# Mixer vector stream: the gated output-projection read and the column copy moved earlier in the iteration

A Trainium2 kernel in raw Bass, reviewed for correctness before it was run.

## The reference

~~~python
import math
import jax
import jax.numpy as jnp
from jax import lax
import numpy as np
D_MODEL = 1024
BATCH = 1
SEQ = 2048
DEPTH = 1
DEC_BATCH = 8
DEC_SEQ = 16
PAST_LEN = 1024
CHUNK = 64
N_BAND = 8
A_WIN = N_BAND * CHUNK
D_MIX = D_MODEL
GROUP_W = D_MIX // 4
H_A = 4
DH_A = GROUP_W // H_A
REL_CLIP = 128
H_B = 4
DH_B = GROUP_W // H_B
H_C = 4
P_C = GROUP_W // H_C
G_C = 2
N_C = 128
CONV_C = 4
XBC_W = GROUP_W + 2 * G_C * N_C
G_D = 4
DG_D = GROUP_W // G_D
SPAT = 128
D_FF = ((8 * D_MODEL // 3 + 127) // 128) * 128
CONV_F = 3
IN_SIZES = (GROUP_W, GROUP_W, GROUP_W, GROUP_W, GROUP_W, GROUP_W, GROUP_W, H_B, H_B, GROUP_W, XBC_W, H_C, GROUP_W, GROUP_W)
W_IN_COLS = sum(IN_SIZES)
EPS = 1e-6
NEG = -1e30
kernel_name = 'hybrid_chunk_streaming_encoder_step'
def _split_cols(a, sizes):
    out, start = [], 0
    for s in sizes:
        out.append(a[..., start:start + s])
        start += s
    return out
def _rmsnorm(x, g):
    xf = x.astype(jnp.float32)
    y = xf * lax.rsqrt(jnp.mean(jnp.square(xf), axis=-1, keepdims=True) + EPS)
    return (y * g.astype(jnp.float32)).astype(x.dtype)
def _layernorm(x, g):
    xf = x.astype(jnp.float32)
    mu = jnp.mean(xf, axis=-1, keepdims=True)
    var = jnp.mean(jnp.square(xf - mu), axis=-1, keepdims=True)
    return ((xf - mu) * lax.rsqrt(var + EPS) * g.astype(jnp.float32)).astype(x.dtype)
def _causal_dwconv(x, buf, w, b):
    t = x.shape[1]
    width = w.shape[0]
    xp = jnp.concatenate([buf.astype(x.dtype), x], axis=1)
    y = b + w[0] * xp[:, 0:t]
    for j in range(1, width):
        y = y + w[j] * xp[:, j:j + t]
    return y, xp[:, xp.shape[1] - (width - 1):]
def _to_chunks(a, nc, length):
    return jnp.moveaxis(a.reshape(a.shape[0], nc, length, *a.shape[2:]), 1, 0)
def _from_chunks(a):
    a = jnp.moveaxis(a, 0, 1)
    return a.reshape(a.shape[0], a.shape[1] * a.shape[2], *a.shape[3:])
def _band_attention(q, k, v, k_hist, v_hist, rel_bias):
    bsz, t, h, dh = q.shape
    p = k_hist.shape[1]
    nq = -(-t // CHUNK)
    tp = nq * CHUNK
    pad_new = ((0, 0), (0, tp - t), (0, 0), (0, 0))
    hist_pad = jnp.zeros((bsz, A_WIN - p, h, dh), q.dtype)
    k_all = jnp.concatenate([hist_pad, k_hist.astype(q.dtype), jnp.pad(k, pad_new)], axis=1)
    v_all = jnp.concatenate([hist_pad, v_hist.astype(q.dtype), jnp.pad(v, pad_new)], axis=1)
    slot = jnp.arange(A_WIN + tp)
    valid = (slot >= A_WIN - p) & (slot < A_WIN + t)
    qc = jnp.pad(q, pad_new).reshape(bsz, nq, CHUNK, h, dh)
    kc = k_all.reshape(bsz, nq + N_BAND, CHUNK, h, dh)
    vc = v_all.reshape(bsz, nq + N_BAND, CHUNK, h, dh)
    vm = valid.reshape(nq + N_BAND, CHUNK)
    k_band = jnp.concatenate([kc[:, j:j + nq] for j in range(N_BAND + 1)], axis=2)
    v_band = jnp.concatenate([vc[:, j:j + nq] for j in range(N_BAND + 1)], axis=2)
    m_band = jnp.concatenate([vm[j:j + nq] for j in range(N_BAND + 1)], axis=1)
    band = (N_BAND + 1) * CHUNK
    dist = A_WIN + jnp.arange(CHUNK)[:, None] - jnp.arange(band)[None, :]
    bias = rel_bias.astype(jnp.float32)[:, jnp.clip(dist, -REL_CLIP, REL_CLIP) + REL_CLIP]
    s = jnp.einsum('bnqhd,bnkhd->bnhqk', qc, k_band).astype(jnp.float32) * (dh ** -0.5) + bias
    s = jnp.where(m_band[None, :, None, None, :], s, NEG)
    pr = jax.nn.softmax(s, axis=-1).astype(v.dtype)
    o = jnp.einsum('bnhqk,bnkhd->bnqhd', pr, v_band)
    return o.reshape(bsz, tp, h * dh)[:, :t]
def _mlstm(q, k, v, ig, lf, c0, n0, m0):
    bsz, t, h, d = q.shape
    length = min(t, CHUNK)
    nc = t // length
    causal = jnp.tril(jnp.ones((length, length), dtype=bool))[None, :, :, None]
    def step(carry, inp):
        c, n, m = carry
        qc, kc, vc, ic, fc = inp
        b = jnp.cumsum(fc, axis=1)
        dmat = jnp.where(causal, b[:, :, None] - b[:, None] + ic[:, None], -jnp.inf)
        m_t = jnp.maximum(b + m[:, None], jnp.max(dmat, axis=2))
        wqk = jnp.exp(dmat - m_t[:, :, None]) * jnp.einsum('bthd,bshd->btsh', qc, kc)
        inter = jnp.exp(b + m[:, None] - m_t)
        num = inter[..., None] * jnp.einsum('bthd,bhde->bthe', qc, c) + jnp.einsum('btsh,bshe->bthe', wqk, vc)
        den = inter * jnp.einsum('bthd,bhd->bth', qc, n) + jnp.sum(wqk, axis=2)
        hout = num / jnp.maximum(jnp.abs(den), jnp.exp(-m_t))[..., None]
        m_last = m_t[:, -1]
        decay = jnp.exp(b[:, -1] + m - m_last)
        ws = jnp.exp(b[:, -1:] - b + ic - m_last[:, None])
        c = decay[..., None, None] * c + jnp.einsum('bsh,bshd,bshe->bhde', ws, kc, vc)
        n = decay[..., None] * n + jnp.einsum('bsh,bshd->bhd', ws, kc)
        return (c, n, m_last), hout
    f32 = jnp.float32
    inp = tuple(_to_chunks(a.astype(f32), nc, length) for a in (q, k, v, ig, lf))
    (c, n, m), hs = lax.scan(step, (c0.astype(f32), n0.astype(f32), m0.astype(f32)), inp)
    return _from_chunks(hs), c, n, m
def _ssd(x, dt, a, bm, cm, h0):
    t = x.shape[1]
    length = min(t, CHUNK)
    nc = t // length
    causal = jnp.tril(jnp.ones((length, length), dtype=bool))[None, :, :, None]
    def step(h, inp):
        xc, dtc, bc, cc = inp
        cs = jnp.cumsum(dtc * a, axis=1)
        dec = jnp.exp(jnp.where(causal, cs[:, :, None] - cs[:, None], -jnp.inf))
        cb = jnp.einsum('bthn,bshn->btsh', cc, bc)
        y = jnp.einsum('btsh,bshp->bthp', cb * dec * dtc[:, None], xc) + jnp.exp(cs)[..., None] * jnp.einsum('bthn,bhpn->bthp', cc, h)
        wl = jnp.exp(cs[:, -1:] - cs) * dtc
        h = jnp.exp(cs[:, -1])[..., None, None] * h + jnp.einsum('bsh,bshp,bshn->bhpn', wl, xc, bc)
        return h, y
    f32 = jnp.float32
    inp = tuple(_to_chunks(z.astype(f32), nc, length) for z in (x, dt, bm, cm))
    h, ys = lax.scan(step, h0.astype(f32), inp)
    return _from_chunks(ys), h
def _spatial_gate(u, v, w_s, b_s):
    bsz, t, _ = v.shape
    nk = -(-t // SPAT)
    tp = nk * SPAT
    vp = jnp.pad(v, ((0, 0), (0, tp - t), (0, 0))).reshape(bsz, nk, SPAT, G_D, DG_D)
    wm = w_s * jnp.tril(jnp.ones((SPAT, SPAT), w_s.dtype))
    f = jnp.einsum('gts,bnsgc->bntgc', wm, vp) + b_s.T[:, :, None]
    return u * f.reshape(bsz, tp, GROUP_W)[:, :t]
def _layer(x, c, k_hist, v_hist, b_c, b_n, b_m, c_ssm, c_conv, f_conv,
           w_ada, b_ada, g_mix, g_ffn, w_in, w_out, a_rel_bias,
           b_i_bias, b_f_bias, b_norm_g,
           c_conv_w, c_conv_b, c_dt_bias, c_a_log, c_d_skip, c_norm_g,
           d_norm_g, d_w_s, d_b_s,
           f_w_gate, f_w_up, f_conv_w, f_conv_b, f_w_down):
    bsz, t, _ = x.shape
    dt_x = x.dtype
    mod = jax.nn.silu(c) @ w_ada + b_ada
    sh1, sc1, gt1, sh2, sc2, gt2 = jnp.split(mod[:, None, :], 6, axis=-1)
    h = _rmsnorm(x, g_mix) * (1 + sc1) + sh1
    proj = h @ w_in
    qa, ka, va, qb, kb, vb, ob, ib, fb, zc, xbc, dtc, ud, vd = _split_cols(proj, IN_SIZES)
    qa = qa.reshape(bsz, t, H_A, DH_A)
    ka = ka.reshape(bsz, t, H_A, DH_A)
    va = va.reshape(bsz, t, H_A, DH_A)
    y_a = _band_attention(qa, ka, va, k_hist, v_hist, a_rel_bias).astype(dt_x)
    keep = min(A_WIN, t)
    new_k = ka[:, t - keep:]
    new_v = va[:, t - keep:]
    igate = ib.astype(jnp.float32) + b_i_bias
    logf = jax.nn.log_sigmoid(fb.astype(jnp.float32) + b_f_bias)
    hb, new_bc, new_bn, new_bm = _mlstm(qb.reshape(bsz, t, H_B, DH_B),
                                        kb.reshape(bsz, t, H_B, DH_B) * (DH_B ** -0.5),
                                        vb.reshape(bsz, t, H_B, DH_B), igate, logf, b_c, b_n, b_m)
    hb = _layernorm(hb, b_norm_g.reshape(H_B, DH_B)).reshape(bsz, t, GROUP_W)
    y_b = (jax.nn.sigmoid(ob) * hb).astype(dt_x)
    xbc, new_conv = _causal_dwconv(xbc, c_conv, c_conv_w, c_conv_b)
    xbc = jax.nn.silu(xbc)
    xs, bm, cm = _split_cols(xbc, (GROUP_W, G_C * N_C, G_C * N_C))
    rep = H_C // G_C
    bm = jnp.repeat(bm.reshape(bsz, t, G_C, N_C), rep, axis=2)
    cm = jnp.repeat(cm.reshape(bsz, t, G_C, N_C), rep, axis=2)
    dt = jax.nn.softplus(dtc.astype(jnp.float32) + c_dt_bias)
    a = -jnp.exp(c_a_log.astype(jnp.float32))
    xs = xs.reshape(bsz, t, H_C, P_C)
    yc, new_ssm = _ssd(xs, dt, a, bm, cm, c_ssm)
    yc = (yc + c_d_skip[:, None] * xs).reshape(bsz, t, GROUP_W)
    y_c = _rmsnorm((yc * jax.nn.silu(zc)).astype(dt_x), c_norm_g)
    ud = jax.nn.gelu(ud)
    vd = _layernorm(jax.nn.gelu(vd), d_norm_g)
    y_d = _spatial_gate(ud, vd, d_w_s, d_b_s).astype(dt_x)
    mix = jnp.concatenate([y_a, y_b, y_c, y_d], axis=-1) @ w_out
    x = x + gt1 * mix
    h2 = _rmsnorm(x, g_ffn) * (1 + sc2) + sh2
    g = h2 @ f_w_gate
    u = h2 @ f_w_up
    gconv, new_fconv = _causal_dwconv(g, f_conv, f_conv_w, f_conv_b)
    x = x + gt2 * ((jax.nn.silu(gconv) * u) @ f_w_down)
    return x, (new_k, new_v, new_bc, new_bn, new_bm, new_ssm, new_conv, new_fconv, vd)
def setup_inputs(seed: int = 0) -> dict:
    key = jax.random.key(seed)
    ks = iter(jax.random.split(key, 48))
    f32 = jnp.float32
    def nrm(shape, s=1.0):
        return s * jax.random.normal(next(ks), shape, f32)
    a_cache = min(A_WIN, PAST_LEN)
    dt0 = jnp.exp(jax.random.uniform(next(ks), (DEPTH, H_C), f32, math.log(1e-3), math.log(1e-1)))
    return {
        'x_prompt': nrm((BATCH, SEQ, D_MODEL)),
        'x_sample': nrm((DEC_BATCH, DEC_SEQ, D_MODEL)),
        'c_prompt': nrm((BATCH, D_MODEL)),
        'c_sample': nrm((DEC_BATCH, D_MODEL)),
        'cache_a_k': nrm((DEPTH, DEC_BATCH, a_cache, H_A, DH_A)),
        'cache_a_v': nrm((DEPTH, DEC_BATCH, a_cache, H_A, DH_A)),
        'state_b_c': nrm((DEPTH, DEC_BATCH, H_B, DH_B, DH_B), 0.1),
        'state_b_n': nrm((DEPTH, DEC_BATCH, H_B, DH_B), 0.1),
        'state_b_m': nrm((DEPTH, DEC_BATCH, H_B)),
        'state_c_ssm': nrm((DEPTH, DEC_BATCH, H_C, P_C, N_C), 0.1),
        'state_c_conv': nrm((DEPTH, DEC_BATCH, CONV_C - 1, XBC_W)),
        'state_ffn_conv': nrm((DEPTH, DEC_BATCH, CONV_F - 1, D_FF)),
        'w_ada': nrm((DEPTH, D_MODEL, 6 * D_MODEL), D_MODEL ** -0.5),
        'b_ada': nrm((DEPTH, 6 * D_MODEL), 0.02),
        'g_norm_mix': 1.0 + nrm((DEPTH, D_MODEL), 0.05),
        'g_norm_ffn': 1.0 + nrm((DEPTH, D_MODEL), 0.05),
        'w_in': nrm((DEPTH, D_MODEL, W_IN_COLS), D_MODEL ** -0.5),
        'w_out': nrm((DEPTH, D_MIX, D_MODEL), D_MIX ** -0.5),
        'a_rel_bias': nrm((DEPTH, H_A, 2 * REL_CLIP + 1), 0.1),
        'b_i_bias': nrm((DEPTH, H_B), 0.1),
        'b_f_bias': jnp.linspace(3.0, 6.0, H_B, dtype=f32)[None] + nrm((DEPTH, H_B), 0.1),
        'b_norm_g': 1.0 + nrm((DEPTH, GROUP_W), 0.05),
        'c_conv_w': nrm((DEPTH, CONV_C, XBC_W), CONV_C ** -0.5),
        'c_conv_b': nrm((DEPTH, XBC_W), 0.02),
        'c_dt_bias': dt0 + jnp.log(-jnp.expm1(-dt0)),
        'c_a_log': jnp.log(jax.random.uniform(next(ks), (DEPTH, H_C), f32, 1.0, 16.0)),
        'c_d_skip': 1.0 + nrm((DEPTH, H_C), 0.1),
        'c_norm_g': 1.0 + nrm((DEPTH, GROUP_W), 0.05),
        'd_norm_g': 1.0 + nrm((DEPTH, GROUP_W), 0.05),
        'd_w_s': nrm((DEPTH, G_D, SPAT, SPAT), 0.5 * SPAT ** -0.5),
        'd_b_s': 1.0 + nrm((DEPTH, G_D, SPAT), 0.1),
        'f_w_gate': nrm((DEPTH, D_MODEL, D_FF), D_MODEL ** -0.5),
        'f_w_up': nrm((DEPTH, D_MODEL, D_FF), D_MODEL ** -0.5),
        'f_conv_w': nrm((DEPTH, CONV_F, D_FF), CONV_F ** -0.5),
        'f_conv_b': nrm((DEPTH, D_FF), 0.02),
        'f_w_down': nrm((DEPTH, D_FF, D_MODEL), D_FF ** -0.5),
        'g_final': 1.0 + nrm((D_MODEL,), 0.05),
    }
def reference(x_prompt, x_sample, c_prompt, c_sample,
              cache_a_k, cache_a_v, state_b_c, state_b_n, state_b_m,
              state_c_ssm, state_c_conv, state_ffn_conv,
              w_ada, b_ada, g_norm_mix, g_norm_ffn, w_in, w_out, a_rel_bias,
              b_i_bias, b_f_bias, b_norm_g,
              c_conv_w, c_conv_b, c_dt_bias, c_a_log, c_d_skip, c_norm_g,
              d_norm_g, d_w_s, d_b_s,
              f_w_gate, f_w_up, f_conv_w, f_conv_b, f_w_down, g_final):
    f32 = jnp.float32
    bp = x_prompt.shape[0]
    xp = x_prompt
    xs = x_sample
    p_states = []
    s_states = []
    for l in range(DEPTH):
        params = (w_ada[l], b_ada[l], g_norm_mix[l], g_norm_ffn[l], w_in[l], w_out[l], a_rel_bias[l],
                  b_i_bias[l], b_f_bias[l], b_norm_g[l],
                  c_conv_w[l], c_conv_b[l], c_dt_bias[l], c_a_log[l], c_d_skip[l], c_norm_g[l],
                  d_norm_g[l], d_w_s[l], d_b_s[l],
                  f_w_gate[l], f_w_up[l], f_conv_w[l], f_conv_b[l], f_w_down[l])
        z_hist = jnp.zeros((bp, 0, H_A, DH_A), xp.dtype)
        xp, sp = _layer(xp, c_prompt, z_hist, z_hist,
                        jnp.zeros((bp, H_B, DH_B, DH_B), f32), jnp.zeros((bp, H_B, DH_B), f32),
                        jnp.zeros((bp, H_B), f32), jnp.zeros((bp, H_C, P_C, N_C), f32),
                        jnp.zeros((bp, CONV_C - 1, XBC_W), xp.dtype),
                        jnp.zeros((bp, CONV_F - 1, D_FF), xp.dtype), *params)
        xs, ss = _layer(xs, c_sample, cache_a_k[l], cache_a_v[l], state_b_c[l], state_b_n[l],
                        state_b_m[l], state_c_ssm[l], state_c_conv[l], state_ffn_conv[l], *params)
        p_states.append(sp)
        s_states.append(ss)
    y_prompt = _rmsnorm(xp, g_final)
    y_sample = _rmsnorm(xs, g_final)
    p_a_k = jnp.stack([s[0] for s in p_states])
    p_a_v = jnp.stack([s[1] for s in p_states])
    p_b_c = jnp.stack([s[2] for s in p_states])
    p_b_n = jnp.stack([s[3] for s in p_states])
    p_b_m = jnp.stack([s[4] for s in p_states])
    p_c_ssm = jnp.stack([s[5] for s in p_states])
    p_c_conv = jnp.stack([s[6] for s in p_states])
    p_ffn_conv = jnp.stack([s[7] for s in p_states])
    s_a_k = jnp.stack([s[0] for s in s_states])
    s_a_v = jnp.stack([s[1] for s in s_states])
    s_b_c = jnp.stack([s[2] for s in s_states])
    s_b_n = jnp.stack([s[3] for s in s_states])
    s_b_m = jnp.stack([s[4] for s in s_states])
    s_c_ssm = jnp.stack([s[5] for s in s_states])
    s_c_conv = jnp.stack([s[6] for s in s_states])
    s_ffn_conv = jnp.stack([s[7] for s in s_states])
    s_d_v = jnp.stack([s[8] for s in s_states])
    return (y_prompt, y_sample, p_a_k, p_a_v, p_b_c, p_b_n, p_b_m, p_c_ssm, p_c_conv, p_ffn_conv,
            s_a_k, s_a_v, s_b_c, s_b_n, s_b_m, s_c_ssm, s_c_conv, s_ffn_conv, s_d_v)
_drawn_inputs = setup_inputs
def setup_inputs(seed=0):
    import zlib
    import numpy as np
    out = dict(_drawn_inputs(seed))
    spreads = {}
    factors = {'a_rel_bias': 33.474,
     'b_norm_g': 7.425,
     'c_d_skip': 6.037,
     'c_norm_g': 3.989,
     'f_conv_b': 7.147,
     'cache_a_k': 3.604,
     'cache_a_v': 3.295,
     'd_b_s': 3.953}
    for name, (base, spread) in spreads.items():
        noise = np.random.default_rng([zlib.crc32(name.encode()), seed]).standard_normal(out[name].shape)
        drawn = base * np.exp(spread * noise) if base else spread * noise
        out[name] = jnp.asarray(drawn.astype(out[name].dtype))
    for name, factor in factors.items():
        out[name] = (out[name] * factor).astype(out[name].dtype)
    return out
~~~

## The kernel before

This version passed the check below.

Parts that the change does not touch are left out, as marked.

~~~python
from contextlib import ExitStack
import concourse.bass as bass
from concourse import mybir
F32 = mybir.dt.float32
F32R = mybir.dt.float32r
ALU = mybir.AluOpType
ACT = mybir.ActivationFunctionType
AX = mybir.AxisListType.X
P = 128
D = 1024
KD = D // P
SEQ = 2048
NT = SEQ // P
NB, TS = 8, 16
GW = 256
H, DH = 4, 64
NSTATE = 128
XW = 768
KX = XW // P
WIN = 3340
X0 = 2056
PW = WIN - XW
FF = 2816
KF = FF // P
EPS = 1e-6
NEG = -1e30
HIST = 512
BAND = HIST + P
NPAST = HIST // P
QA, KA, VA, QB, KB, VB, OB, IB, FB, ZC, DT, UD, VD = (
    0, 256, 512, 768, 1024, 1280, 1536, 1792, 1796, 1800, 2056, 2060, 2316)
A0 = IB - 2 * GW
AW = PW - A0
# ... lines 34 to 69 left out
def new_pools(nc, ctx):
    def sb(name, shape, dt=F32):
        return ctx.enter_context(nc.sbuf_tensor(name, list(shape), dt))
    def ps(name, shape, dt=F32):
        return ctx.enter_context(nc.psum_tensor(name, list(shape), dt))
# ... lines 75 to 124 left out
def modulation(nc, sem, A, S, c, const_program, keep, w_in_sb):
    with ExitStack() as ctx:
        sb, ps = new_pools(nc, ctx)
        NS = 1 + NB
        NG = 6 * D // 512
# ... lines 130 to 152 left out
        def _(sp):
# ... lines 154 to 165 left out
            sp.wait_ge(s_gatek, 8)
            sp.dma_start(S["ffn_gate"], keep["ffn_gate"][:]).then_inc(s_gout, 16)
            sp.wait_ge(s_gout, 16)
        @block.scalar
# ... lines 170 to 177 left out
        def _(dve):
# ... lines 179 to 188 left out
            for a, norm in enumerate(("mix", "ffn")):
                nc.vector.tensor_copy(keep[norm + "_shift"][:], cols[:, 2 * a]).then_inc(s_colk, 1)
                nc.vector.tensor_scalar(keep[norm + "_scale"][:], cols[:, 2 * a + 1], 1.0, None, ALU.add
                                        ).then_inc(s_v, 1)
# ... lines 193 to 241 left out
def projection(nc, sem, A, S, c, keep, w_in_sb):
    with ExitStack() as ctx:
# ... lines 244 to 261 left out
        NU = len(groups) + 2
# ... lines 263 to 610 left out
ROWS = 8
R_INTER, R_FLOOR, R_WB, R_CS, R_WC, R_A, R_NCS, R_DT = range(ROWS)
def mixers(nc, sem, A, O, S, c, keep, ya_sample):
    with ExitStack() as ctx:
# ... lines 615 to 634 left out
        ends = [sb(f"ends{j}", [H, 2, NB]) for j in range(2)]
        col = [sb(f"col{j}", [P, ROWS, H]) for j in range(2)]
        qkb = sb("qkb", [DH, 2 * H, P])
        dec_arg = sb("dec_arg", [P, 2 * H, P])
# ... lines 639 to 650 left out
        yt = sb("yt", [P, KD, P])
        prod = sb("prod2", [P, D])
        ss2, rs2_m, rs2 = sb("ss2", [P, 1]), sb("rs2_m", [P, 1]), sb("rs2", [P, 1])
        sc_ps, pr_ps = ps("sc_ps", [P, 1024]), ps("pr_ps", [P, 1024])
        b01, b23 = ps("b01", [P, 1024]), ps("b23", [P, 1024])
        DEC = 512 - 2 * H * NB
        names = """rows_turned qk_turned scores_done cols_turned pv_done bcast_done qkb_turned cb_done qk_done
            xsb_turned nums_done ys_done state_ps_done f_done y_turned out_done h2_turned
            load_done0 load_done1 tile_stored
            gelu_done tap0_done softplus_done xc_done rows_exp prob_done prob_kept gate_tanh qkb_kept dec_exp xsb_kept
            sq_c_done yt_kept sq2_done xn2_done h2_kept
            v1_copied v1w_done xd_done rstd_d_done dec_masked rstd_b_done rstd_c_done rstd_2_done xwl_done skip_done
            qk_kept rows_in conv_done max_done args_done rows_done cols_kept var_done vn_done ya_done dec_ready
            w_done g_done yb_centred yz_done x2_done y_ready states_done probs_turned
            f_read score_read out_read nums_read h2_half load_b0 load_b1
            dve_step act_step pool_step params_loaded w_out_loaded spatial_turned alog_exp setup_dve
            vall_loaded xres_loaded""".split()
        E = {n: sem("m_" + n) for n in names}
        s_load_a, s_load_b = [E["load_done0"], E["load_done1"]], [E["load_b0"], E["load_b1"]]
        s_final, s_final2, s_ones = sem("m_final_stored"), sem("m_sample_stored"), sem("m_ones")
        N_PARAMS = 16
        steps_of = {}
        def engines(scope):
# ... lines 674 to 689 left out
            def blocks(i):
                return (i + 1) if isinstance(i, int) and i < NPAST else NPAST + 1
            def later(t, n=1):
                return not (isinstance(t.i, int) and t.i < n)
            W1 = DH + 1
            heads = "p (h d) -> p h d"
            def tensor_iteration(pe, t1, t2, t3):
                T = nc.tensor
                if t1:
                    p, i = pt_a[t1.parity], t1.i
                    pe.wait_ge(s_load_a[t1.parity], t1.pair * 48 + 48)
                    if later(t1):
                        pe.wait_ge(E["rows_in"], t1.i * 1)
                        if not sample:
                            pe.wait_ge(E["prob_kept"], t1.i * H)
                    if later(t1, 2):
                        pe.wait_ge(E["f_read"], t1.i - 1)
                    for n, at in enumerate((IB, FB, DT)):
                        last = T.transpose(sc_ps[0:H, 640 + n * P:640 + (n + 1) * P], p[:, at - A0:at - A0 + H], c["ident"][:])
                    last.then_inc(E["rows_turned"], 1)
                    if not sample:
                        for a in range(4):
                            last = T.transpose(pr_ps[:, a * P:(a + 1) * P], p[:, a * P:(a + 1) * P], c["ident"][:])
                        last.then_inc(E["qk_turned"], 1)
                        nk = blocks(i)
# ... lines 715 to 740 left out
                def attend(h):
# ... lines 742 to 746 left out
                    if h == 0:
                        pe.wait_ge(E["cols_kept"], t1.done)
                    else:
                        pe.wait_ge(E["prob_kept"], t1.nth(h - 1, H))
                    for m in range(nk):
                        last = T.transpose(pr_ps[:, m * P:(m + 1) * P], prob[h % 2][:, m * P:(m + 1) * P], c["ident"][:])
                    last.then_inc(E["probs_turned"], 1)
                    pe.wait_ge(E["prob_kept"], t1.nth(h, H))
                    if h == 0:
                        pe.wait_ge(E["vall_loaded"], 16)
                        if later(t1):
                            pe.wait_ge(E["ya_done"], t1.i * 1)
                    for m in range(nk):
                        if isinstance(i, int):
                            v = v_all[:, i - (nk - 1) + m, h * DH:(h + 1) * DH]
                        else:
                            v = v_all[:, bass.ds(i + (m - (nk - 1)), 1), h * DH:(h + 1) * DH].rearrange("p o d -> p (o d)")
                        last = T.matmul(pr_ps[:, 768 + h * DH:768 + (h + 1) * DH], prob_t[h % 2][:, m * P:(m + 1) * P], v,
                                        start=(m == 0), stop=(m == nk - 1))
                    last.then_inc(E["pv_done"], 1)
# ... lines 767 to 769 left out
                if t3:
                    pe.wait_ge(E["w_out_loaded"], 16)
                    for half in range(2):
                        for k in range(KD):
                            last = T.matmul(b23[:, half * 512:(half + 1) * 512], yt[:, k, :],
                                            w_out[:, k, half * 512:(half + 1) * 512], start=(k == 0), stop=(k == KD - 1))
                    last.then_inc(E["out_done"], 1)
                if t2:
                    pe.wait_ge(E["qkb_kept"], t2.done)
# ... lines 779 to 783 left out
                if t1:
                    pe.wait_ge(E["rows_done"], t1.done)
                    for r in range(ROWS):
                        last = T.matmul(pr_ps[:, 640 + r * H:640 + (r + 1) * H], row[:, r, :], c["ident"][0:H, 0:H],
                                        start=True, stop=True)
                    last.then_inc(E["cols_turned"], 1)
                if t2:
                    if t3:
                        pe.wait_ge(E["out_read"], t3.done)
                    pe.wait_ge(E["xc_done"], t2.done)
                    for g in range(2):
                        last = T.matmul(b23[:, g * P:(g + 1) * P], xc[t2.parity][:, 2 + g, :], xc[t2.parity][:, 4 + g, :],
                                        start=True, stop=True)
                    if not sample:
                        T.matmul(b23[:, DEC:DEC + 2 * H], c["ones"][0:H, :], ends[t2.parity][:, :, 0:H], start=True, stop=True)
                    for n, rows in enumerate((DH, P)):
                        for h in range(H if sample else 0):
                            at = DEC + (n * H + h) * batch
                            last = T.matmul(b23[0:rows, at:at + batch], c["pick"][:, h, 0:rows], ends[t2.parity][:, n, 0:batch],
                                            start=True, stop=True)
                    for h in range(H):
                        last = T.matmul(b23[:, 512 + h * P:512 + (h + 1) * P], qkb[:, H + h, :], qkb[:, h, :], start=True, stop=True)
                    last.then_inc(E["qk_done"], 1)
                attend(0)
# ... lines 808 to 813 left out
                if t3:
                    pe.wait_ge(E["xn2_done"], t3.done)
                    for k in range(4):
                        last = T.transpose(b01[:, 512 + k * P:512 + (k + 1) * P], prod[:, k * P:(k + 1) * P], c["ident"][:])
                    last.then_inc(E["h2_turned"], 1)
                attend(2)
                if t3:
                    pe.wait_ge(E["h2_half"], t3.nth(0, 2))
                    for k in range(4):
                        last = T.transpose(b01[:, 512 + k * P:512 + (k + 1) * P], prod[:, (4 + k) * P:(5 + k) * P], c["ident"][:])
                    last.then_inc(E["h2_turned"], 1)
                if t2:
                    pe.wait_ge(E["g_done"], t2.done)
                    pe.wait_ge(E["v1_copied"], t2.done)
                    pe.wait_ge(E["xsb_kept"], t2.done)
                    if later(t2):
                        pe.wait_ge(E["states_done"], t2.i * 1)
                    for h in range(H):
                        last = T.matmul(b01[:, h * W1:(h + 1) * W1], wt[:, h, :], v1[:, h, :], start=True, stop=True)
                    if not sample:
                        for h in range(H):
                            last = T.matmul(b23[:, h * W1:(h + 1) * W1], qkb[:, h, :], cst[:, h, :], start=True, stop=True)
                        last.then_inc(E["nums_done"], 1)
                    else:
# ... lines 838 to 853 left out
                    for h in range(H):
                        last = T.matmul(b23[:, 512 + h * DH:512 + (h + 1) * DH], gt[:, h, :], xdt[:, h, :], start=True,
                                        stop=True)
                    if not sample:
                        for h in range(H):
                            last = T.matmul(b23[:, 768 + h * DH:768 + (h + 1) * DH], xc[t2.parity][:, 4 + h // 2, :],
                                            hst[:, h, :], start=True, stop=True)
                    last.then_inc(E["ys_done"], 1)
                attend(3)
                if t2:
                    kb = KB - QB
                    if not sample:
# ... lines 866 to 876 left out
                        for h in range(H):
                            last = T.matmul(b23[:, h * DH:(h + 1) * DH], xs_b[:, GW + h // 2 * P:GW + (h // 2 + 1) * P],
                                            xwl[:, h, :], start=True, stop=True)
                        last.then_inc(E["state_ps_done"], 1)
# ... lines 881 to 903 left out
            def scalar_iteration(act, step, t1, t2, t3):
                a = nc.scalar
                if t3:
                    act.wait_ge(E["y_turned"], t3.done)
                    if later(t3):
                        act.wait_ge(E["tile_stored"], t3.i * 32)
                    a.activation(yt[:], b01[:].rearrange("p (k t) -> p k t", k=KD), ACT.Copy).then_inc(E["yt_kept"], 1)
# ... lines 911 to 925 left out
                def probs(h):
                    if not t1 or sample:
                        return
                    act.wait_ge(E["max_done"], t1.nth(h, H))
                    if h == 0 and later(t1):
                        act.wait_ge(E["ya_done"], t1.i * 1)
                    a.activation(prob[h % 2][:, 0:w], score[h % 2][:, 0:w], ACT.Exp, bias=nmax[:, h:h + 1],
                                 accum_out=total[:, h:h + 1]).then_inc(E["prob_done"], 1)
                def keep_probs(h):
# ... lines 935 to 937 left out
                    if h >= 2:
                        act.wait_ge(E["pv_done"], t1.nth(h - 2, H))
                    elif later(t1):
                        act.wait_ge(E["pv_done"], t1.i * H + (h - 1))
                    a.activation(prob_t[h % 2][:, 0:w], pr_ps[:, 0:w], ACT.Copy).then_inc(E["prob_kept"], 1)
                probs(0)
                if t1:
                    p, uv, sz = pt_a[t1.parity], uvs[t1.parity], szs[t1.parity]
                    act.wait_ge(s_load_a[t1.parity], t1.pair * 48 + 48)
                    if later(t1, 2):
                        act.wait_ge(E["y_ready"], t1.i - 1)
                    step(a.activation(uv[:], p[:, UD - A0:UD - A0 + 2 * GW], ACT.Gelu_apprx_tanh))
                    a.activation(sz[:], p[:, ZC - A0:ZC - A0 + GW], ACT.Silu).then_inc(E["gelu_done"], 1)
                    if sample:
                        act.wait_ge(scope["xt_loaded"], 16 * scope["xt_dmas"])
                    if later(t1):
                        act.wait_ge(E["xc_done"], t1.i * 1)
                    for k in range(KX):
# ... lines 956 to 958 left out
                    act.wait_ge(E["conv_done"], t1.done)
                    if later(t1, 2):
                        act.wait_ge(E["ys_done"], t1.i - 1)
                    a.activation(xc[t1.parity][:], acc[:], ACT.Silu).then_inc(E["xc_done"], 1)
# ... lines 963 to 967 left out
                if t3:
                    act.wait_ge(E["x2_done"], t3.done)
                    a.activation(prod[:], xr[:], ACT.Square, accum_out=ss2[:]).then_inc(E["sq2_done"], 1)
                keep_probs(1)
                if t3:
                    act.wait_ge(E["rstd_2_done"], t3.done)
                    a.activation(prod[:], xr[:], ACT.Copy, scale=rs2[:, 0:1]).then_inc(E["xn2_done"], 1)
                probs(2)
                if t2:
                    act.wait_ge(E["xsb_turned"], t2.done)
                    if later(t2) and not sample:
                        act.wait_ge(E["state_ps_done"], t2.i * 1)
                    a.activation(xs_b[:], b01[:, 0:512], ACT.Copy).then_inc(E["xsb_kept"], 1)
                    act.wait_ge(s_load_b[t2.parity], t2.pair * 16 + 16)
                    if later(t2):
                        act.wait_ge(E["y_ready"], t2.i * 1)
                    a.activation(to[:], pt_b[t2.parity][:, OB - QB:OB - QB + GW], ACT.Tanh, scale=0.5
                                 ).then_inc(E["gate_tanh"], 1)
                def keep_h2(half):
                    if not t3 or sample:
                        return
                    act.wait_ge(E["h2_turned"], t3.nth(half, 2))
                    for k in range(4):
                        kk = half * 4 + k
                        ins = a.activation(yt[:, kk, :], b01[:, 512 + k * P:512 + (k + 1) * P], ACT.Identity,
                                           scale=keep["ffn_scale"][:, kk, 0:1], bias=keep["ffn_shift"][:, kk, 0:1])
                    ins.then_inc(E["h2_half"], 1)
                keep_h2(0)
# ... lines 996 to 1003 left out
            def pool_iteration(pool, step, t1, t2, t3):
# ... lines 1005 to 1011 left out
                if t2:
                    cl = col[t2.parity]
                    pool.wait_ge(s_load_b[t2.parity], t2.pair * 16 + 16)
                    pool.wait_ge(E["cols_kept"], t2.done)
                    if later(t2):
                        pool.wait_ge(E["ys_done"], t2.i * 1)
                        if not sample:
# ... lines 1019 to 1033 left out
                if t2:
                    pool.wait_ge(E["xsb_kept"], t2.done)
                    if later(t2):
                        pool.wait_ge(E["sq_c_done"], t2.i * 1)
                    xs = xs_b[:, 0:GW].rearrange(heads, h=H)
# ... lines 1039 to 1045 left out
            def vector_iteration(dve, step, t1, t2, t3):
                v = nc.vector
                if t1:
# ... lines 1049 to 1053 left out
                    if not sample:
                        dve.wait_ge(E["qk_turned"], t1.done)
                        qk = pr_ps[:, 0:512].rearrange("p (a t) -> p a t", a=4)
                        v.tensor_copy(q_z[0:64, 0:4:2, :], qk[0:64, 0:2, :]).then_inc(E["qk_kept"], 1)
                        v.tensor_copy(q_z[64:128, 1:4:2, :], qk[64:128, 0:2, :]).then_inc(E["qk_kept"], 1)
# ... lines 1059 to 1085 left out
                    step(v.tensor_tensor(row[:, R_A, :], ig[:], nb[:], ALU.add))
                    step.settle()
                    for n, (lo, hi) in enumerate(segments):
                        ins = v.tensor_tensor_scan(mx[:, lo:hi], row[:, R_A, lo:hi], row[:, R_A, lo:hi], m0[:, n:n + 1],
                                                   ALU.max, ALU.max)
                    step(v.tensor_copy(bcj[:, 1, :], arg[:, 3, :]))
                    step.settle()
                    step(v.tensor_scalar(row[:, R_NCS, :], arg[:, 3, :], -1.0, None, ALU.mult))
                    step(v.tensor_tensor(arg[:, 1, :], nb[:], mx[:], ALU.subtract))
                    step(v.tensor_scalar(bcj[:, 0, :], mx[:], -1.0, None, ALU.mult))
                    if not sample:
                        step(v.tensor_scalar(arg[:, 0, :], mx[:], m0[:, 0:1], -1.0, ALU.subtract, ALU.mult))
                        step(v.tensor_scalar(arg[:, 2, :], row[:, R_A, :], mx[:, P - 1:P], None, ALU.subtract))
                        step(v.tensor_scalar(arg[:, 4, :], arg[:, 3, :], arg[:, 3, P - 1:P], -1.0, ALU.subtract, ALU.mult))
                        step.settle()
                        v.tensor_tensor(m0[:], mx[:, P - 1:P], nb[:, P - 1:P], ALU.subtract).then_inc(E["args_done"], 1)
                    else:
                        def streams(ap):
                            return ap.rearrange("h (b t) -> h b t", b=NB)
                        step(v.tensor_tensor(streams(arg[:, 0, :]), spread(m0[:], 2, TS), streams(mx[:]), ALU.subtract))
                        step(v.tensor_tensor(streams(arg[:, 2, :]), streams(row[:, R_A, :]), spread(mx[:, TS - 1:P:TS], 2, TS),
                                             ALU.subtract))
                        step(v.tensor_tensor(streams(arg[:, 4, :]), spread(arg[:, 3, TS - 1:P:TS], 2, TS),
                                             streams(arg[:, 3, :]), ALU.subtract))
                        step.settle()
                        v.tensor_tensor(m0[:], mx[:, TS - 1:P:TS], nb[:, TS - 1:P:TS], ALU.subtract).then_inc(E["args_done"], 1)
                scores(0)
                if t1:
                    dve.wait_ge(E["tap0_done"], t1.done)
                    for tap in range(1, 4):
                        for k in range(KX):
                            ins = v.scalar_tensor_tensor(chan(acc, k), x_view(t1, tap)[:, k], taps_c[:, tap, k:k + 1],
                                                         chan(acc, k), ALU.mult, ALU.add)
                        if tap < 3:
                            step(ins)
                            step.settle()
                    ins.then_inc(E["conv_done"], 1)
                    dve.wait_ge(E["rows_exp"], t1.done)
                    for n, r in enumerate((R_INTER, R_CS)):
                        if sample:
                            step(v.tensor_copy(ends[t1.parity][:, n, :], row[:, r, TS - 1:P:TS]))
                        else:
                            step(v.tensor_scalar(ends[t1.parity][:, n, 0:H], c["ident"][0:H, 0:H], row[:, r, P - 1:P], None,
                                                 ALU.mult))
                    v.tensor_tensor(row[:, R_WC, :], row[:, R_WC, :], row[:, R_DT, :], ALU.mult).then_inc(E["rows_done"], 1)
                if t2:
                    dve.wait_ge(E["cols_kept"], t2.done)
                    dve.wait_ge(E["bcast_done"], t2.done)
                    if later(t2):
                        dve.wait_ge(E["g_done"], t2.i * 1)
                    for n, r in enumerate((R_A, R_NCS)):
                        for h in range(H):
                            at = n * 512 + h * P
                            ins = v.tensor_scalar(dec_arg[:, n * H + h, :], b01[:, at:at + P], col[t2.parity][:, r, h:h + 1], 0.0,
                                                  ALU.add, ALU.min)
                    ins.then_inc(E["dec_ready"], 1)
                if t2:
                    step(v.bn_stats(stats[:], uvs[t2.parity][:, GW:2 * GW]))
                if t3:
                    dve.wait_ge(E["out_done"], t3.done)
                    dve.wait_ge(E["xres_loaded"], t3.i * 16 + 16)
                    if later(t3):
                        dve.wait_ge(E["h2_turned"], t3.i * 2)
                    v.tensor_tensor(prod[:], b23[:], keep["mix_gate"][:, 1 if sample else 0, :], ALU.mult
                                    ).then_inc(E["out_read"], 1)
                    dve.wait_ge(E["out_read"], t3.done)
                    v.tensor_tensor(xr[:], xr[:], prod[:], ALU.add).then_inc(E["x2_done"], 1)
                elif t2:
                    step.settle()
                if t2:
                    v.bn_aggr(mv[:], stats[:]).then_inc(E["var_done"], 1)
                if t3 and sample:
                    for half in range(2):
                        ks = slice(half * 4, half * 4 + 4)
                        dve.wait_ge(E["h2_turned"], t3.nth(half, 2))
                        h2 = yt[:, ks, :].rearrange("p k (b t) -> p k b t", b=NB)
                        step(v.tensor_tensor(h2, b01[:, 512:1024].rearrange("p (k b t) -> p k b t", k=4, b=NB),
                                             spread(keep["ffn_scale"][:, ks, 1:], 3, TS), ALU.mult))
                        step.settle()
                        v.tensor_tensor(h2, h2, spread(keep["ffn_shift"][:, ks, 1:], 3, TS), ALU.add
                                        ).then_inc(E["h2_half"], 1)
                if t1:
                    dve.wait_ge(E["cols_turned"], t1.done)
                    v.tensor_copy(col[t1.parity][:], pr_ps[:, 640:640 + ROWS * H].rearrange("p (r h) -> p r h", r=ROWS)
                                  ).then_inc(E["cols_kept"], 1)
                scores(1)
                scores(2)
                if t2:
                    uv, sz, cl, yj = uvs[t2.parity], szs[t2.parity], col[t2.parity], y[t2.parity]
                    dve.wait_ge(E["rstd_d_done"], t2.done)
                    if later(t2):
                        dve.wait_ge(E["f_done"], t2.i * 1)
                    step(v.tensor_scalar(vn[:], uv[:, GW:2 * GW], mv[:, 0:1], rs_d[:, 0:1], ALU.subtract, ALU.mult))
                    step.settle()
                    v.tensor_tensor(vn[:], vn[:], gd[:], ALU.mult).then_inc(E["vn_done"], 1)
                    dve.wait_ge(E["dec_masked"], t2.done)
                    dve.wait_ge(E["qk_done"], t2.done)
                    step(v.scalar_tensor_tensor(wt[:], b23[:, 512:1024].rearrange("p (h t) -> p h t", h=H), DH ** -0.5,
                                                dec_arg[:, 0:H, :], ALU.mult, ALU.mult))
                    for grp in range(2):
                        ins = v.tensor_tensor(gt[:, 2 * grp:2 * grp + 2, :], spread(b23[:, grp * P:(grp + 1) * P], 1, 2),
                                              dec_arg[:, H + 2 * grp:H + 2 * grp + 2, :], ALU.mult)
                    ins.then_inc(E["g_done"], 1)
                def mixer_d():
                    dve.wait_ge(E["f_done"], t2.done)
                    v.tensor_tensor(fd, sc_ps[:, 640:640 + GW].rearrange(heads, h=H),
                                    spread(scope["bs"][:], 2, DH), ALU.add).then_inc(E["f_read"], 1)
                    dve.wait_ge(E["f_read"], t2.done)
                    step(v.tensor_tensor(yj[:, 3 * GW:4 * GW].rearrange(heads, h=H), fd,
                                         uv[:, 0:GW].rearrange(heads, h=H), ALU.mult))
                scores(3)
                if t2:
                    if not sample:
                        dve.wait_ge(E["nums_done"], t2.done)
                        step(v.tensor_tensor(nums[:], b23[:, 0:H * W1].rearrange("p (h e) -> p h e", h=H),
                                             spread(cl[:, R_INTER, :], 2, W1), ALU.mult))
                    else:
                        wide = scope["wide"]
                        for h in range(H):
                            dve.wait_ge(scope["n2_done"], h + 1)
                            for half in range(2):
                                ins = v.tensor_tensor(wide[:, 4 * half:4 * half + 4, :],
                                                      sc_ps[:, half * 512:half * 512 + 4 * W1].rearrange("p (b e) -> p b e", b=4),
                                                      spread(c["stream"][:, 4 * half:4 * half + 4], 2, W1), ALU.mult)
                            ins.then_inc(scope["n2_used"], 1)
                            dve.wait_ge(scope["n2_used"], h + 1)
                            step(v.tensor_reduce(nums[:, h, :], wide[:].rearrange("p b e -> p e b"), AX, ALU.add))
                            step.settle()
                        step(v.tensor_tensor(nums[:], nums[:], spread(cl[:, R_INTER, :], 2, W1), ALU.mult))
                    step.settle()
# ... lines 1216 to 1240 left out
                    if not sample:
                        step(v.tensor_tensor(yz3, b23[:, 768:1024].rearrange(heads, h=H),
                                             spread(cl[:, R_CS, :], 2, DH), ALU.mult))
                    else:
# ... lines 1245 to 1252 left out
                    step.settle()
                    step(v.tensor_tensor(yz[:], yz[:], b23[:, 512:768], ALU.add))
                    dve.wait_ge(E["skip_done"], t2.done)
                    step.settle()
# ... lines 1257 to 1267 left out
                if t1 and not sample:
                    dve.wait_ge(E["pv_done"], t1.nth(H - 1, H))
                    if later(t1, 2):
                        dve.wait_ge(E["y_turned"], t1.i - 1)
                    step(v.reciprocal(inv[:], total[:]))
                    step.settle()
                    v.tensor_tensor(y[t1.parity][:, 0:GW].rearrange(heads, h=H),
                                    pr_ps[:, 768:1024].rearrange(heads, h=H), spread(inv[:], 2, DH), ALU.mult
                                    ).then_inc(E["ya_done"], 1)
                elif t1:
                    step(v.tensor_copy(y[t1.parity][:, 0:GW], ya_sample[:]))
                if t2:
                    if not sample:
                        dve.wait_ge(E["state_ps_done"], t2.done)
                        step(v.tensor_tensor(cst[:], cst[:], spread(b23[0:DH, DEC:DEC + H], 2, W1), ALU.mult))
                        step(v.tensor_tensor(hst[:], hst[:], spread(b23[:, DEC + H:DEC + 2 * H], 2, DH), ALU.mult))
                        step.settle()
                        step(v.scalar_tensor_tensor(cst[:, :, 0:DH], b01[0:DH, 512:768].rearrange(heads, h=H),
                                                    DH ** -0.5, cst[:, :, 0:DH], ALU.mult, ALU.add))
                        step(v.scalar_tensor_tensor(cst[:, :, DH], b01[0:DH, 768:768 + H], DH ** -0.5, cst[:, :, DH],
                                                    ALU.mult, ALU.add))
                        v.tensor_tensor(hst[:], hst[:], b23[:, 0:256].rearrange("p (h e) -> p h e", h=H), ALU.add
                                        ).then_inc(E["states_done"], 1)
                    else:
# ... lines 1292 to 1304 left out
                        for n in range(2 * H):
                            h = n % H
                            if n < H:
                                dec = spread(b23[0:DH, DEC + h * NB:DEC + (h + 1) * NB], 2, W1)
                                step(v.tensor_tensor(cst[:, h], cst[:, h], dec, ALU.mult))
                                dve.wait_ge(scope["n2_done"], 2 * H + n + 1)
# ... lines 1311 to 1318 left out
                            else:
                                dec = spread(b23[:, DEC + (H + h) * NB:DEC + (H + h + 1) * NB], 2, DH)
                                step(v.tensor_tensor(hst[:, h], hst[:, h], dec, ALU.mult))
                                dve.wait_ge(scope["n2_done"], 2 * H + n + 1)
# ... lines 1323 to 1374 left out
        with ExitStack() as pctx:
# ... lines 1376 to 1384 left out
            band, cst, hst, m0 = (scope[n] for n in ("band", "cst", "hst", "m0"))
            ssm_out = prod[0:DH, 0:512]
            tensor_iteration, scalar_iteration, pool_iteration, vector_iteration = engines(scope)
            block = pctx.enter_context(nc.Block())
            @block.sync
            def _(sp):
# ... lines 1391 to 1397 left out
                def load_x(i):
                    sp.dma_start(xr[:], A["x_prompt"][0, bass.ds(i * P, P), :]).then_inc(E["xres_loaded"], 16)
                params = [(row_par[:, n:n + 1], A[name].rearrange("a h -> h a"))
                          for n, name in enumerate(("b_i_bias", "b_f_bias", "c_dt_bias", "c_a_log"))]
# ... lines 1402 to 1465 left out
            def _(pe):
# ... lines 1467 to 1473 left out
                for h in range(H):
                    last = nc.tensor.transpose(pr_ps[0:DH, h * P:(h + 1) * P], hst[:, h, :], c["ident"][:])
                last.then_inc(E["spatial_turned"], 1)
            @block.scalar
# ... lines 1478 to 1493 left out
            def _(dve):
# ... lines 1495 to 1511 left out
                dve.wait_ge(E["spatial_turned"], 2)
                v.tensor_copy(ssm_out, pr_ps[0:DH, 0:512]).then_inc(ready, 1)
                steps_of["dve"] = step
        with ExitStack() as sctx:
# ... lines 1516 to 1532 left out
            def _(sp):
# ... lines 1534 to 1549 left out
                sp.dma_start(pt_b[0][:], S["proj"][SEQ:SEQ + P, QB:IB]).then_inc(s_load_b[0], 16)
                sp.dma_start(xr[:], A["x_sample"].rearrange("b t d -> (b t) d")).then_inc(E["xres_loaded"], 16)
                for k in range(KX):
                    view = xt[0][:].rearrange("p (k b t) -> p k b t", k=KX, b=NB)[:, k]
# ... lines 1554 to 1574 left out
            def _(pe):
# ... lines 1576 to 1590 left out
                for b in range(NB):
                    if b >= 2:
                        pe.wait_ge(s_k, 5 + b - 1)
                    for h in range(H):
                        last = nc.tensor.transpose(pr_ps[0:DH, b % 2 * 512 + h * P:b % 2 * 512 + (h + 1) * P],
                                                   hst[:, h, b, :], c["ident"][:])
                    last.then_inc(s_t, 1)
# ... lines 1598 to 1604 left out
            def _(dve):
# ... lines 1606 to 1617 left out
                for b in range(NB):
                    dve.wait_ge(s_t, 6 + b)
                    v.tensor_copy(ssm[:, b * H:(b + 1) * H, :],
                                  pr_ps[0:DH, b % 2 * 512:b % 2 * 512 + 512].rearrange("p (h n) -> p h n", h=H)
                                  ).then_inc(s_k, 1)
def feed_forward(nc, sem, A, O, S, c, keep):
    with ExitStack() as ctx:
# ... lines 1625 to 1627 left out
        NSP, MAXT, HALF = len(spans), 768, 384
        NCH, NPASS = 2, 2
        TP = HALF // P
        LAST = NSP - 1
# ... lines 1632 to 1643 left out
        ffn_gate = sb("ffn_gate_in", [P, 2, D])
        y, prod = sb("y", [P, D]), [sb(f"prod{j}", [P, D]) for j in range(2)]
        g_fin = sb("g_fin", [P, D])
        ss, mean, rstd = sb("ff_ss", [P, 2]), sb("ff_mean", [P, 2]), sb("ff_rstd", [P, 2])
# ... lines 1648 to 1670 left out
        SLOT = KF + NPASS * KF // 2
# ... lines 1672 to 1846 left out
        def _(act):
# ... lines 1848 to 1881 left out
            def squares(i):
                act.wait_ge(s_x3, i + 1)
                a_.activation(prod[i % 2][:], xr[i % 2][:], ACT.Square, accum_out=ss[:, i % 2:i % 2 + 1]).then_inc(s_ss, 1)
            def tile_part(k, tiles):
                if 1 <= k <= len(tiles):
# ... lines 1887 to 1931 left out
        def _(dve):
# ... lines 1933 to 1990 left out
            def residual(i):
                dve.wait_ge(s_read, i + 1)
                dve.wait_ge(s_xr[i % 2], 16 * (i // 2 + 1))
                v.tensor_tensor(xr[i % 2][:], xr[i % 2][:], prod[i % 2][:], ALU.add).then_inc(s_x3, 1)
            def finish(i):
                dve.wait_ge(s_rstd, i + 1)
# ... lines 1997 to 2023 left out
            for s in range(NSP):
# ... lines 2025 to 2030 left out
                PER = 2 * (4 + (s > 0) + 2 * (s == LAST))
# ... lines 2032 to 2062 left out
def kernel_body(nc, A, O):
    with ExitStack() as ctx:
        sb, _ = new_pools(nc, ctx)
        sem = Semaphores(nc)
        S = {name: nc.dram_tensor("scratch_" + name, shape, F32, kind="Internal").ap() for name, shape in {
# ... lines 2068 to 2087 left out
class Semaphores:
# ... lines 2089 to 2094 left out
    def __call__(self, name):
        assert name not in self.made, name
        self.made[name] = self.nc.alloc_semaphore(name=name)
# ... lines 2098 to 2101 left out
_INS = ["x_prompt", "x_sample", "c_prompt", "c_sample", "cache_a_k", "cache_a_v", "state_b_c", "state_b_n", "state_b_m",
# ... lines 2103 to 2105 left out
_OUTS = {
# ... lines 2107 to 2111 left out
def kernel(**inputs):
# ... lines 2113 to 2117 left out
    for name in _INS:
# ... lines 2119 to 2123 left out
        A[name] = nc.dram_tensor(f"in_{name}", a.shape, F32, kind="ExternalInput").ap()
    O = {name: nc.dram_tensor(f"out_{name}", shape, F32, kind="ExternalOutput").ap() for name, shape in _OUTS.items()}
# ... lines 2126 to 2129 left out
~~~

## The change

The change reorders VectorE work in the three-stage mixer pipeline so that TensorE waits less. The gated read of the output projection out of `b23` (`out_read`) now runs before the decay arguments of tile t2, which frees `b23` sooner for the qk matmuls. The copy of the turned row statistics (`cols_kept`) moves ahead of the `bn_stats` and residual work, so `attend(0)` can start sooner. The residual add stays in place, where its `out_read` wait should by then cost nothing.

~~~diff
--- before.py
+++ after.py
@@ -1127,8 +1127,15 @@
                         else:
                             step(v.tensor_scalar(ends[t1.parity][:, n, 0:H], c["ident"][0:H, 0:H], row[:, r, P - 1:P], None,
                                                  ALU.mult))
                     v.tensor_tensor(row[:, R_WC, :], row[:, R_WC, :], row[:, R_DT, :], ALU.mult).then_inc(E["rows_done"], 1)
+                if t3:
+                    dve.wait_ge(E["out_done"], t3.done)
+                    dve.wait_ge(E["xres_loaded"], t3.i * 16 + 16)
+                    if later(t3):
+                        dve.wait_ge(E["h2_turned"], t3.i * 2)
+                    v.tensor_tensor(prod[:], b23[:], keep["mix_gate"][:, 1 if sample else 0, :], ALU.mult
+                                    ).then_inc(E["out_read"], 1)
                 if t2:
                     dve.wait_ge(E["cols_kept"], t2.done)
                     dve.wait_ge(E["bcast_done"], t2.done)
                     if later(t2):
@@ -1138,17 +1145,15 @@
                             at = n * 512 + h * P
                             ins = v.tensor_scalar(dec_arg[:, n * H + h, :], b01[:, at:at + P], col[t2.parity][:, r, h:h + 1], 0.0,
                                                   ALU.add, ALU.min)
                     ins.then_inc(E["dec_ready"], 1)
+                if t1:
+                    dve.wait_ge(E["cols_turned"], t1.done)
+                    v.tensor_copy(col[t1.parity][:], pr_ps[:, 640:640 + ROWS * H].rearrange("p (r h) -> p r h", r=ROWS)
+                                  ).then_inc(E["cols_kept"], 1)
                 if t2:
                     step(v.bn_stats(stats[:], uvs[t2.parity][:, GW:2 * GW]))
                 if t3:
-                    dve.wait_ge(E["out_done"], t3.done)
-                    dve.wait_ge(E["xres_loaded"], t3.i * 16 + 16)
-                    if later(t3):
-                        dve.wait_ge(E["h2_turned"], t3.i * 2)
-                    v.tensor_tensor(prod[:], b23[:], keep["mix_gate"][:, 1 if sample else 0, :], ALU.mult
-                                    ).then_inc(E["out_read"], 1)
                     dve.wait_ge(E["out_read"], t3.done)
                     v.tensor_tensor(xr[:], xr[:], prod[:], ALU.add).then_inc(E["x2_done"], 1)
                 elif t2:
                     step.settle()
@@ -1163,12 +1168,8 @@
                                              spread(keep["ffn_scale"][:, ks, 1:], 3, TS), ALU.mult))
                         step.settle()
                         v.tensor_tensor(h2, h2, spread(keep["ffn_shift"][:, ks, 1:], 3, TS), ALU.add
                                         ).then_inc(E["h2_half"], 1)
-                if t1:
-                    dve.wait_ge(E["cols_turned"], t1.done)
-                    v.tensor_copy(col[t1.parity][:], pr_ps[:, 640:640 + ROWS * H].rearrange("p (r h) -> p r h", r=ROWS)
-                                  ).then_inc(E["cols_kept"], 1)
                 scores(1)
                 scores(2)
                 if t2:
                     uv, sz, cl, yj = uvs[t2.parity], szs[t2.parity], col[t2.parity], y[t2.parity]
~~~

## The check

The check is the build for the chip, then a run in the instruction-level simulator with its race detector on. The run must end, and the outputs must be finite and agree with the reference within bounds. The ways it can end:

A. it passes
B. a data race: two accesses to the same memory (SBUF, PSUM or DRAM) that nothing orders, a PSUM bank conflict among them
C. a semaphore race: a wait that different increments can meet, or an increment or clear that is not ordered with a wait and can change what the wait sees
D. deadlock or hang: instructions wait on each other for ever, whether the build finds the cycle, the simulator stops, or the run times out
E. NaN or inf turns up in an output or on the way
F. wrong values: finite, but they differ from the reference by more than the check allows
G. a read of memory that was never written or still holds another tile's data, or an access out of bounds
H. the build refuses the kernel: no space, an operand or instruction that the hardware rules do not allow, or a check of the builder such as low-precision accumulation
I. the chip stops the program with an error

## The review, before the run

Riskiest first: same-engine dependencies on VectorE that were closed by a wait whose producer has now moved.

**`stats`, `bn_stats` to `bn_aggr`.** This place deserves the least trust.
- The old order with t2 and t3 both present was `step(v.bn_stats(stats[:], ...))`, the `prod` multiply incrementing `out_read`, `dve.wait_ge(E["out_read"], t3.done)`, the `xr` add, then `v.bn_aggr(mv[:], stats[:])`.
- The multiply followed `bn_stats` on an in-order engine, so its completion also proved that `stats` was written. That is why the settle sits in `elif t2: step.settle()` and runs only without t3.
- The new order is multiply (`out_read`), eight decay ops, column copy, `bn_stats`, `wait_ge(out_read, t3.done)`, `xr` add, `bn_aggr`.
- At the first full trip (t1=2, t2=1, t3=0) the wait is for the multiply issued before `bn_stats`. It says nothing about `bn_stats`.
- `step()` increments `dve_step` for `bn_stats`, but nothing waits on it before `bn_aggr`. The `xr` add only increments `x2_done`, which VectorE does not wait on here.
- So the write and read of `stats` are ordered only by program order, on every prompt trip with t2 and t3.

The Trainium skill's VectorE page says that the drain between two vector ops does not make a same-engine read-after-write safe. It also reports that one intervening op hid the effect in measurement, and the `xr` add is such an op. That is timing, not a semaphore edge. The kernel never relies on it: the conv taps settle although six ops separate dependent accesses, and `cst` settles across the `hst` multiply. A race detector that needs those settles should report this pair.

**`prod` and `xr`.** The `prod` write to the `xr` add is still closed by the `out_read` wait. Reuse of `prod` against TensorE's transposes is held by `h2_turned >= t3.i*2`, which moved along with the multiply. `xres_loaded` moved too and still precedes the add. Safe.

**`b23`.** `out_done` precedes the read. TensorE waits `out_read >= t3.done` before the qk matmuls overwrite the banks. The read only happens earlier. Safe.

**`pr_ps` columns 640:672.** The copy waits for `cols_turned >= t1.done`. `attend(0)` waits for `cols_kept >= t1.done` before writing `pr_ps`, and ScalarE's `keep_probs` comes after that. No bank conflict found.

**`col[parity]`.** The copy writes t1's parity, while the decay ops just before it read t2's. Readers of the same parity belong to the previous trip. GpSimd's visible uses there appear to be closed by VectorE's waits on `skip_done` and `state_ps_done`, though part of that code is not shown.

**`dec_arg`.** It still waits for `cols_kept`, `bcast_done` and `g_done` under the same counts. Running after the multiply adds no hazard.

**Deadlock.** The shown TensorE code issues `out_done` and then `cols_turned`. The latter needs `rows_done`, which VectorE has already signalled, and `qkb_kept` from ScalarE. Nothing visible there needs this trip's `x2_done`, `var_done` or `cols_kept`. `dec_ready` still precedes `x2_done`. No cycle found.

**Semaphore counts.** Each moved instruction keeps one increment per tile: `out_read` one, `cols_kept` one. No wait value changed, and VectorE alone raises both, in its own order, so no ambiguous wait appears on them.

**Sample tile.** With a single tile the stages do not coincide, so t2 alone takes `step.settle()`. The sample path is unaffected.

**Shapes, space, numerics.** No operand, allocation or formula changed. If the simulator executed in order without checking, the values would be unchanged.

Chances: A 8%, B 84%, C 2%, D 2%, E 0.5%, F 2%, G 1%, H 0.3%, I 0.2%.

Forecast: B.

## The result

The version failed with a data race.

~~~text
RaceCondition: Single-core race (core 0)
READ(stats) without proper synchronization with prior op WRITE(stats) which is DVE instruction #435, but this READ is only synchronized with DVE instructions through #425.
Prior Instruction I-4579 : DVE BNStats out=[dt.float32@stats_set:[[6, 128], [1, 6]]] in=[dt.float32@uv1_set+256:[[512, 128], [1, 256]]]  update:S[m_dve_step]++1
Current Instruction I-4582 : DVE BNStatsAggregate out=[dt.float32@mv_set:[[2, 128], [1, 2]]] in=[dt.float32@stats_set:[[6, 128], [1, 6]]]  update:S[m_var_done]++1
~~~

## The repair

A later version passed the same check. Against the failing version:

~~~diff
--- before.py
+++ after.py
@@ -1122,18 +1122,20 @@
                     ins.then_inc(E["conv_done"], 1)
                     dve.wait_ge(E["rows_exp"], t1.done)
                     for n, r in enumerate((R_INTER, R_CS)):
                         if sample:
                             step(v.tensor_copy(ends[t1.parity][:, n, :], row[:, r, TS - 1:P:TS]))
                         else:
                             step(v.tensor_scalar(ends[t1.parity][:, n, 0:H], c["ident"][0:H, 0:H], row[:, r, P - 1:P], None,
                                                  ALU.mult))
                     v.tensor_tensor(row[:, R_WC, :], row[:, R_WC, :], row[:, R_DT, :], ALU.mult).then_inc(E["rows_done"], 1)
+                if t2:
+                    step(v.bn_stats(stats[:], uvs[t2.parity][:, GW:2 * GW]))
                 if t3:
                     dve.wait_ge(E["out_done"], t3.done)
                     dve.wait_ge(E["xres_loaded"], t3.i * 16 + 16)
                     if later(t3):
                         dve.wait_ge(E["h2_turned"], t3.i * 2)
                     v.tensor_tensor(prod[:], b23[:], keep["mix_gate"][:, 1 if sample else 0, :], ALU.mult
                                     ).then_inc(E["out_read"], 1)
                 if t2:
                     dve.wait_ge(E["cols_kept"], t2.done)
@@ -1144,20 +1146,18 @@
                         for h in range(H):
                             at = n * 512 + h * P
                             ins = v.tensor_scalar(dec_arg[:, n * H + h, :], b01[:, at:at + P], col[t2.parity][:, r, h:h + 1], 0.0,
                                                   ALU.add, ALU.min)
                     ins.then_inc(E["dec_ready"], 1)
                 if t1:
                     dve.wait_ge(E["cols_turned"], t1.done)
                     v.tensor_copy(col[t1.parity][:], pr_ps[:, 640:640 + ROWS * H].rearrange("p (r h) -> p r h", r=ROWS)
                                   ).then_inc(E["cols_kept"], 1)
-                if t2:
-                    step(v.bn_stats(stats[:], uvs[t2.parity][:, GW:2 * GW]))
                 if t3:
                     dve.wait_ge(E["out_read"], t3.done)
                     v.tensor_tensor(xr[:], xr[:], prod[:], ALU.add).then_inc(E["x2_done"], 1)
                 elif t2:
                     step.settle()
                 if t2:
                     v.bn_aggr(mv[:], stats[:]).then_inc(E["var_done"], 1)
                 if t3 and sample:
                     for half in range(2):
~~~

## Which parts matter

Each of these was run through the same check:

- only the part of the repair at lines 1131 to 1131 (from `if t3:`) of the failing version: failed with a data race ("RaceCondition: Single-core race (core 0) / WRITE(stats) without proper synchronization with prior op WRITE(stats) which is DVE instruction #331, but this WRITE is only synchronized with DVE instructions through #330. / Prior Instruction I-4411 : DVE BNStats out=[dt.float32@stats_set:[[6, 128], [1, 6]]] in=[dt.float32@uv0_set+256:[[512, 128], [1, 256]]]  update:S[m_dve_step]++1")
- only the part of the repair at lines 1153 to 1154 (from `if t2:`) of the failing version: read memory that it had not written, or went out of bounds ("RuntimeError: Attempt to read data for sbuf tensor stats (id: 92) accessed memory that's potentially conflicting with /   - k_t (line 72, ")

## Why

**Cause.** The change moved the multiply that reads `b23` and increments `out_read` above `step(v.bn_stats(stats[:], ...))`. The wait on it, `dve.wait_ge(E["out_read"], t3.done)`, stayed below.

Before the change, when t2 and t3 were both present, VectorE ran `bn_stats`, the multiply, the wait, the `xr` add and `bn_aggr`. The multiply came after `bn_stats` on an in-order engine, so its increment also proved that `stats` was written. That wait was the only edge from `bn_stats` to `bn_aggr`, because `step.settle()` stands under `elif t2:` and is skipped whenever t3 is present.

After the change the same wait, with the same value, is met by a multiply older than `bn_stats`. The increment that `step()` puts on `dve_step` for `bn_stats` is not waited on before `bn_aggr`. The `xr` add increments `x2_done`, on which VectorE does not wait here.

**The tool's numbers.** With t1, t2 and t3 present, and counting only engine instructions, the code gives:
- the multiply is taken as #425, the last op that the message calls ordered;
- the decay ops, `2 * H` = 8 of them, are #426 to #433;
- the column copy is #434;
- `bn_stats` is #435.

That matches the message: the prior write is #435, and the read is synchronized only through #425. The operand `uv1_set` fits t2=1 with t3=0, the first trip that has both, if parity is the tile number modulo 2. The definition of parity is not among the printed lines.

**The repair.** It moves `bn_stats` in front of the multiply and deletes it from its later place. Completion of the multiply then again implies completion of `bn_stats`, so the existing `out_read` wait covers `bn_aggr`. A trip with t2 and no t3 still takes `step.settle()`. This restores a real ordering by a semaphore and is a cure; it does not merely silence the detector.

**The two halves were run alone.**
- With only the insertion, `stats` is written twice per t2 trip. The tool reports a write after a write: the first is #331, and the second is ordered only through #330. The numbers fit a trip without t3. There #330 would be the op that increments `rows_done`, directly before the inserted `bn_stats`. TensorE waits for `rows_done` before it increments `cols_turned`, and VectorE waits for `cols_turned` before the column copy. That wait therefore proves everything through #330 and nothing about #331.
- With only the deletion, this `bn_stats` is gone, and the tool refuses a read of `stats` as potentially conflicting with `k_t`; the check counts this as memory not written or out of bounds.

Both halves are needed, as the two ends of one move.

**Not involved.** The early column copy, the early multiply and the decay ops after it are all kept in the version that passed. With `bn_stats` in front of the early multiply, the check passed.

**Not settled.** Making the `step.settle()` before `bn_aggr` run with t3 as well should also close the race; this was not run. The runs do not show what values the failing version would have produced.

## On a chip

The Trainium skill's page on VectorE says that the drain after a vector op does not make a same-engine read-after-write safe, so the missing wait is a real gap. The same page reports that one intervening vector op removed the stale reads it measured, and the `xr` add stands between `bn_stats` and `bn_aggr`, so harm may never appear. That pair of instructions is not among the cases measured there, and nothing shown settles it.

## The review in hindsight

The review forecast B and named the pair of instructions that the tool reported. The deciding step was to write out VectorE's old and new order side by side and ask what the unchanged wait still proved: "the wait is for the multiply issued before `bn_stats`", followed by "It says nothing about `bn_stats`."

It also saw that `step.settle()` under `elif t2:` does not run when t3 is present, and that the intervening `xr` add is no semaphore edge. It judged how strict the detector is from settles already in the kernel, such as those between conv taps. The trip it named, t1=2, t2=1, t3=0, fits the `uv1_set` operand in the message.

Its clearance of the other moved lines agrees with the repaired version, which keeps them and passed. The one slip seen is a count that the argument does not need: with `KX` equal to 6, five other ops, not six, stand between two conv taps on the same `k`.

## What to carry to other kernels

When an instruction that signals a semaphore moves up its engine's stream, list every earlier instruction whose completion its increment used to prove, not only its own operands. Anything it has overtaken loses that cover, even though every count and wait value stays the same. Look hardest at branches that skip an explicit settle because another wait happens to stand there. Here an op between the write and the read on the same engine did not count as ordering for the race detector.
